# A change to a kernel

A Trainium2 kernel in raw Bass. Each change is traced through the code before it is run; then its result is given, and at the end why.

## The inputs

From the reference program:

~~~python
D_MODEL = 1024
BATCH = 1
SEQ = 256
DEPTH = 2
GRID_W = 64
D_GROUP = 256
N_GROUPS = 4
D_MIX = N_GROUPS * D_GROUP
HEAD_DIM = 64
CONV_A_WIDTH = 31
CONV_B_WIDTH = 3
SWA_Q_HEADS = D_GROUP // HEAD_DIM
SWA_KV_HEADS = 2
SWA_WINDOW = 128
SWA_BLOCK = 128
NA_HEADS = D_GROUP // HEAD_DIM
NA_KH_MAX = 8
NA_KW = 16
ROPE_THETA = 10000.0
EPS = 1e-6
NEG_INF = -1e30
SPLIT_SIZES = (
    D_GROUP, D_GROUP, D_GROUP,
    D_GROUP, D_GROUP, D_GROUP, D_GROUP,
    SWA_Q_HEADS * HEAD_DIM, SWA_KV_HEADS * HEAD_DIM,
    SWA_KV_HEADS * HEAD_DIM, D_GROUP,
    NA_HEADS * HEAD_DIM, NA_HEADS * HEAD_DIM,
    NA_HEADS * HEAD_DIM, D_GROUP,
)
D_IN = sum(SPLIT_SIZES)
D_MIX_2 = D_MODEL
FOX_WIDTH = D_MIX_2 // 4
DIL_WIDTH = D_MIX_2 // 4
HGRN_WIDTH = D_MIX_2 // 2
FOX_HEADS = FOX_WIDTH // HEAD_DIM
DIL_HEADS = DIL_WIDTH // HEAD_DIM
HGRN_EXPAND = 128
HGRN_HEADS = HGRN_WIDTH // HGRN_EXPAND
HGRN_VDIM = HGRN_WIDTH // HGRN_HEADS
HGRN_FDIM = HGRN_HEADS * HGRN_EXPAND
def setup_inputs(seed=0):
    out = dict(first_inputs(seed))
    for name, value in second_inputs(seed + 1).items():
        if name != "x":
            out[name + "_2"] = value
    return out
def setup_inputs(seed=0):
    import zlib
    import numpy as np
    out = dict(_drawn_inputs(seed))
    spreads = {}
    factors = {'conv_a_b': 4.641,
     'ln_a_g': 3.039,
     'ln_a_b': 8.0,
     'swa_sink': 8.0,
     'na_rpb': 5.955,
     'ffn1_norm_2': 4.644,
     'mix_norm_2': 4.104,
     'hgrn_lower_bounds_2': 31.968,
     'hgrn_out_norm_2': 22.678,
     'ffn2_norm_2': 5.581,
     'final_norm_2': 8.283}
    for name, (base, spread) in spreads.items():
        noise = np.random.default_rng([zlib.crc32(name.encode()), seed]).standard_normal(out[name].shape)
        drawn = base * np.exp(spread * noise) if base else spread * noise
        out[name] = jnp.asarray(drawn.astype(out[name].dtype))
    for name, factor in factors.items():
        out[name] = (out[name] * factor).astype(out[name].dtype)
    return out
~~~

## The kernel

This version passes the check below. Parts that the changes do not touch are left out, as marked.

~~~python
from contextlib import ExitStack
import numpy as np
import concourse.bass as bass
from concourse import mybir
F32 = mybir.dt.float32
F32R = mybir.dt.float32r
I32 = mybir.dt.int32
U8 = mybir.dt.uint8
ACT = mybir.ActivationFunctionType
ALU = mybir.AluOpType
X = mybir.AxisListType.X
P = 128
D = 1024
S = 256
KT = D // P
NT = S // P
DEPTH = 2
G = 256
HD = 64
NH = 4
# ... lines 21 to 23 left out
GRID_W = 64
GRID_ROWS = S // GRID_W
RPB_ROWS = 15
RPB_COLS = 31
NA_KW = 16
F = 2816
FT = F // P
RING = 3
# ... lines 32 to 40 left out
FF_COL = 3 * G
# ... lines 42 to 46 left out
NPROJ = 14
NWOUT = 4
LAYER_1 = NPROJ + NWOUT
FFN = FT + FT // 2
# ... lines 51 to 64 left out
C_ID, C_ROT1, C_SWAP, C_ROT2, C_COS, C_SIN, C_SWA, C_FOX, C_DIL, C_NA, C_FREQ, NCONST = (
    0, 128, 256, 384, 512, 768, 1024, 1536, 2048, 2560, 2624, 2626)
LEVELS = 7
# ... lines 68 to 95 left out
    for at, m in ((C_SWA, swa), (C_FOX, causal), (C_DIL, dil)):
# ... lines 97 to 109 left out
def stacks_kernel(nc, a, out):
    with ExitStack() as ctx:
# ... lines 112 to 115 left out
        def sem(name):
            return ctx.enter_context(nc.semaphore(name))
# ... lines 118 to 125 left out
        proj = sb("proj", [P, NPROJ, 2 * S])
# ... lines 127 to 130 left out
        tmp = sb("tmp", [P, 2 * S])
        y_f = sb("y_f", [P, 2 * S])
# ... lines 133 to 135 left out
        at_in = sb("at_in", [P, 2, NH, P])
        at_x = sb("at_x", [P, NH, P])
        cst = sb("cst", [P, NCONST])
        masks = sb("masks", [P, LEVELS + 1, P], U8)
        cos2 = sb("cos2", [P, S])
        sin2 = sb("sin2", [P, S])
# ... lines 142 to 147 left out
        sink_all = sb("sink_all", [P, DEPTH * NH])
        sink = sb("sink", [P, NH])
        foxb_all = sb("foxb_all", [NH, DEPTH])
        wff_all = sb("wff_all", [P, DEPTH, KT * NH])
# ... lines 152 to 158 left out
        minus_half = sb("minus_half", [P, 8])
# ... lines 160 to 163 left out
        bn_raw = sb("bn_raw", [P, NT, 6])
        bn = sb("bn", [P, NT, 2])
        ln_rstd = sb("ln_rstd", [P, NT])
# ... lines 167 to 171 left out
        conv_acc = wk[:, o1:o1 + 2 * S].rearrange("p (c w) -> p c w", c=2)
# ... lines 173 to 177 left out
        ident = cst[:, C_ID:C_ID + P]
# ... lines 179 to 187 stand in the diff
        big = psum("big", [P, 4, 512])
        mix = psum("mix", [P, 512])
        aux = psum("aux", [P, 512])
        scratch = nc.dram_tensor("rpb_rows", (DEPTH * NH * RPB_ROWS, P), F32)
        shifted = nc.dram_tensor("rpb_shifted", (DEPTH * NH * RPB_ROWS, GRID_W, GRID_W), F32).ap()
        raw_in = [sem(f"raw_in{r}") for r in range(RING)]
# ... lines 194 to 198 left out
        rows_in, const_in = sem("rows_in"), sem("const_in")
        rpb_a, rpb_b = sem("rpb_a"), sem("rpb_b")
# ... lines 201 to 204 left out
        par_ready = sem("par_ready")
# ... lines 206 to 212 stand in the diff
        xn_ready = sem("xn_ready")
# ... lines 214 to 222 left out
        aux_written, aux_read = sem("aux_written"), sem("aux_read")
# ... lines 224 to 228 left out
        conv_ready = sem("conv_ready")
# ... lines 230 to 242 left out
        ho_ready, hms_ready, hon_ready = sem("ho_ready"), sem("hms_ready"), sem("hon_ready")
# ... lines 244 to 250 left out
        def rows_of(w, l):
            return w.rearrange("l (k p) c -> p l k c", p=P)[:, l]
        block = ctx.enter_context(nc.Block())
        @block.sync
        def _(sp):
# ... lines 256 to 261 left out
            def mixer(base, l, w_in, w_out, order, cols, wout):
                for i, name in enumerate(order):
                    src = rows_of(w_in, l)[:, :, cols[name]:cols[name] + G]
                    dst = w_raw[:, i % RING, :].rearrange("p (k c) -> p k c", k=KT)
                    load(base, 0, i, (dst[:, 0:4], src[:, 0:4]), (dst[:, 4:8], src[:, 4:8]))
                for j, g in enumerate(wout):
                    src = rows_of(w_out, l)
                    dst = w_raw[:, (NPROJ + j) % RING, :].rearrange("p (k c) -> p k c", k=2)
                    load(base, 0, NPROJ + j, (dst[:, 0], src[:, 2 * g]), (dst[:, 1], src[:, 2 * g + 1]))
            def ffn(base, l, wg, wu, wd):
                def gate_up(b, i, col):
                    dst = w_raw[:, i % RING, :].rearrange("p (k c) -> p k c", k=KT)
                    load(b, 0, i, (dst[:, :, 0:P], rows_of(wg, l)[:, :, bass.ds(col, P)]),
                         (dst[:, :, P:G], rows_of(wu, l)[:, :, bass.ds(col, P)]))
                def down(b, i, tile):
                    dst = w_raw[:, i % RING, :].rearrange("p (k c) -> p k c", k=2)
                    src = wd.rearrange("l (k p) c -> p l k c", p=P)[:, l]
# ... lines 279 to 289 left out
            with sp.Fori(0, DEPTH) as l:
                mixer(l * LAYER_1, l, a["w_in"], a["w_out"], ORDER_1, COLS_1, WOUT_1)
            with sp.Fori(0, DEPTH) as l:
                base = l * LAYER_2 + BASE_2
# ... lines 294 to 300 stand in the diff
                sp.wait_ge(out_ready, t + 1)
                sp.dma_start(out[0, t * P:(t + 1) * P, :], x[:, t, :]).then_inc(stored, 16)
            sp.wait_ge(stored, 16 * NT)
        @block.scalar
        def _(act):
            links = [0]
            def link(ins):
                links[0] += 1
                ins.then_inc(act_chain, 1)
                act.wait_ge(act_chain, links[0])
# ... lines 311 to 313 left out
            def round_hi(base, base3, i):
                r = i % RING
                act.wait_ge(raw_in[r], (base3 + i // RING) * 32 + 32)
                act.wait_ge(slot_done, base + i + 1)
                nc.scalar.activation(w_hi[:, r, :], w_raw[:, r, :], ACT.Copy).then_inc(hi_ready, 1)
            def norm(k, gk):
                for t in range(NT):
                    act.wait_ge(x_ready, k * 2 + t + 1)
                    nc.scalar.activation(xn[:, t, :], x[:, t, :], ACT.Square,
                                         accum_out=ss[:, t:t + 1]).then_inc(ss_ready, 1)
                if gk is None:
                    return
                for b in range(4):
                    act.wait_ge(xT_ready, gk * 4 + b + 1)
                    nc.scalar.activation(h_tile(h_hi, b), bank(b), ACT.Copy).then_inc(hhi_ready, 1)
# ... lines 329 to 331 left out
            def gate_tanh(p, g):
                act.wait_ge(gate_done, g + 1)
                nc.scalar.activation(tanh[:], proj[:, p, :], ACT.Tanh, scale=0.5).then_inc(tanh_ready, 1)
# ... lines 335 to 344 left out
            def pt_copy(un, u, mx):
                act.wait_ge(pt_written, un + u + 3)
                act.wait_ge(mix_written, mx + 1)
# ... lines 348 to 368 stand in the diff
            lb = parB_all[:, :, B_LB:B_LB + 4]
            nc.scalar.activation(hss.rearrange("p (l c) -> p l c", l=2), lb, ACT.Exp).then_inc(setup_act, 1)
            act.wait_ge(setup_dve, 2)
            nc.scalar.activation(parB_all[:, :, B_A:B_A + 4], parB_all[:, :, B_A:B_A + 4], ACT.Ln)
            nc.scalar.activation(parB_all[:, :, B_C1:B_C1 + 4], parB_all[:, :, B_C1:B_C1 + 4], ACT.Ln,
# ... lines 374 to 389 stand in the diff
                    round_hi(base, base3, i + RING)
                    if name == "a_v":
                        act.wait_ge(pj_read, l * NPROJ + i + 3)
                        gate_tanh(i, l * GATES_1 + gates)
                        gates += 1
                    if name in ("c_z", "d_z", "b_z", "a_z"):
                        act.wait_ge(pj_read, l * NPROJ + i + 3)
# ... lines 397 to 405 left out
                act.wait_ge(gate_done, l * GATES_1 + GATES_1 + 1)
# ... lines 407 to 420 stand in the diff
                    nc.scalar.activation(tmp_act[parity][:, 0:S], pj[:, parity, 0:S], ACT.Silu)
# ... lines 422 to 426 left out
                with act.Fori(0, FFN_TURNS) as j:
                    for i in range(2, 8):
                        s = (i - 2) // 3
                        if (i - 2) % 3 < 2:
# ... lines 431 to 437 stand in the diff
                pb2, fb = l * PROJ_2, l * (2 * FT)
                act.wait_ge(par_ready, l + DEPTH + 1)
# ... lines 440 to 445 stand in the diff
                    round_hi(mb, mb3, i + RING)
                    own_copy = pb2 + (2 * NPROJ + 2 * 1 + FT + i + 1)
# ... lines 448 to 471 left out
                    if 0 <= lv <= LEVELS:
# ... lines 473 to 475 left out
                        for side, src in ((1, fwd), (0, rev)):
                            ins = nc.scalar.activation(
                                ex.rearrange("p (n s h) -> p n s h", s=2, h=half_n)[:, :, side],
                                src.rearrange("p (n s h) -> p n s h", s=2, h=half_n)[:, :, side], ACT.Exp)
                        ins.then_inc(exp_ready, 1)
                    if SC_2 <= i < SC_2 + 4:
# ... lines 482 to 488 stand in the diff
                        load_gain(l * 3 + 5)
                ffn(l * 3 + 5, mb + LAYER_1, mb3 + LAYER_1 // RING, fb + FT)
            norm(DEPTH * 3 + 3, None)
        @block.vector
        def _(dve):
            links = [0]
            def link(ins):
                links[0] += 1
                ins.then_inc(dve_chain, 1)
                dve.wait_ge(dve_chain, links[0])
# ... lines 499 to 502 left out
            def split_lo(base, i):
                r = i % RING
                dve.wait_ge(hi_ready, base + i + 1)
                v.tensor_tensor(w_lo[:, r, :], w_raw[:, r, :], w_hi[:, r, :].bitcast(F32),
                                ALU.subtract).then_inc(lo_ready, 1)
# ... lines 508 to 519 left out
            def norm(k, gk):
                for _, ins in scaled(k, xn):
                    ins.then_inc(xn_ready, 1)
                for b in range(4):
                    dve.wait_ge(hhi_ready, gk * 4 + b + 1)
                    v.tensor_tensor(h_tile(h_lo, b), bank(b), h_tile(h_hi, b).bitcast(F32),
                                    ALU.subtract).then_inc(h_ready, 1)
# ... lines 527 to 563 left out
            def rotate(n, q, cos, sin, width, out):
# ... lines 565 to 567 left out
                dve.wait_ge(aux_written, n + 1)
                v.tensor_tensor(tmp[:, 0:w].rearrange(view, s=S), aux[:, 0:w].rearrange(view, s=S),
                                sin.unsqueeze(1).to_broadcast(shape), ALU.mult).then_inc(aux_read, 1)
                link(v.tensor_tensor(out.rearrange(view, s=S), q.rearrange(view, s=S),
                                     cos.unsqueeze(1).to_broadcast(shape), ALU.mult))
                dve.wait_ge(aux_read, n + 2)
                v.tensor_tensor(out, out, tmp[:, 0:w], ALU.add).then_inc(qk_ready, 1)
            dve.wait_ge(x_in, 16)
            dve.sem_inc(x_ready, 2)
            dve.sem_inc(lo_ready, 3)
            dve.sem_inc(sc_read, 1)
            dve.sem_inc(mix_read, 1)
            dve.sem_inc(aux_read, 1)
# ... lines 581 to 594 stand in the diff
            link(v.tensor_copy(parB_all[:, :, 0:B_ROWS],
                               aux[:, 2 * P:2 * P + DEPTH * B_ROWS].rearrange("p (l c) -> p l c", l=DEPTH)))
# ... lines 597 to 601 left out
            v.tensor_tensor(raw[1], raw[1], t0, ALU.subtract).then_inc(setup_dve, 1)
            dve.wait_ge(setup_act, 1)
# ... lines 604 to 612 left out
            for l in range(DEPTH):
                v.tensor_scalar(parB_all[:, l, B_A:B_A + 4], lb[l], LB_FLOOR, LN_SPLIT, ALU.max, ALU.max)
                v.tensor_scalar(parB_all[:, l, B_C1:B_C1 + 4], lb[l], LB_FLOOR, LN_SPLIT, ALU.max, ALU.min)
# ... lines 616 to 641 stand in the diff
                base, un, ax = l * LAYER_1, l * 4, [0]
                AX = lambda: l * AUX_1 + ax[0]
                def step_aux():
                    n = AX()
                    ax[0] += 1
                    return n
                v.tensor_copy(parA[:], parA_all[:, l, :])
                for s_, h in enumerate(HORDER):
                    v.tensor_copy(sink[:, s_:s_ + 1], sink_all[:, bass.ds(l * NH + h, 1)])
# ... lines 651 to 656 stand in the diff
                    for j in range(j0, j1):
                        for c in range(2):
                            w = parA[:, A_CW + 2 * j + c:A_CW + 2 * j + c + 1]
                            src = conv_in[:, c, j:j + S]
# ... lines 661 to 672 left out
                ix = {n: i for i, n in enumerate(ORDER_1)}
                two = "p (c s) -> p c s"
                def gated_y(u, kt):
# ... lines 676 to 679 left out
                    dve.wait_ge(aux_written, n + 1)
                    v.scalar_tensor_tensor(out=yv, in0=aux[:, 0:2 * P].rearrange("p (c s) -> p c s", s=P), scalar=0.5,
                                           in1=g[:, :, cols], op0=ALU.mult, op1=ALU.mult).then_inc(aux_read, 1)
                    dve.wait_ge(aux_read, n + 2)
                    split_y(yv, kt, cols, yc_ready if u < 2 else yd_ready, l * 2 + u % 2 + 1)
                lnx = proj[:, ix["a_v"], :].rearrange("p (t c) -> p t c", t=NT)
                for i, name in enumerate(ORDER_1):
                    if i == 7:
# ... lines 688 to 705 stand in the diff
                        gates += 1
                        if name == "a_v":
                            v.scalar_tensor_tensor(out=conv_in[:, :, PAD_A:PAD_A + S], in0=tanh[:].rearrange(two, s=S),
                                                   scalar=1.0, in1=proj[:, ix["a_u"], :].rearrange(two, s=S),
                                                   op0=ALU.add, op1=ALU.mult).then_inc(gate_done, 1)
                            dve.wait_ge(gate_done, l * GATES_1 + gates + 1)
                        else:
                            v.scalar_tensor_tensor(out=proj[:, i, :], in0=tanh[:], scalar=1.0, in1=proj[:, i, :],
                                                   op0=ALU.add, op1=ALU.mult).then_inc(gate_done, 1)
                            dve.wait_ge(gate_done, l * GATES_1 + gates + 1)
                    if i == 4:
                        rotate(step_aux(), proj[:, ix["c_q"], :], cst[:, C_COS:C_COS + S], cst[:, C_SIN:C_SIN + S],
                               2, proj[:, ix["c_q"], :])
                    if i == 5:
                        rotate(step_aux(), proj[:, ix["c_kv"], 0:S], cst[:, C_COS:C_COS + S],
                               cst[:, C_SIN:C_SIN + S], 1, kc[:, 0, :])
# ... lines 722 to 751 left out
                    if name == "b_z":
# ... lines 753 to 755 left out
                        split_y(y_f[:].rearrange(two, s=S), 2, slice(0, S), yb_ready, l + 1)
                    if 2 <= i < 12:
# ... lines 758 to 763 stand in the diff
                for c in range(2):
                    ins = v.tensor_scalar(conv_acc[:, c], aux[:, c * S:(c + 1) * S], parA[:, A_LG + c:A_LG + c + 1],
                                          parA[:, A_LB + c:A_LB + c + 1], ALU.mult, ALU.add)
                    ins.then_inc(aux_read if c else ln_half, 1)
                dve.wait_ge(aux_read, n + 2)
                dve.wait_ge(ln_half, l + 1)
                dve.sem_inc(ln_ready, 1)
                dve.wait_ge(ln_tanh, l + 1)
                ca = conv_acc.rearrange("p c w -> p (c w)")
                link(v.scalar_tensor_tensor(out=ca, in0=tanh[:], scalar=1.0, in1=ca, op0=ALU.add, op1=ALU.mult))
                link(v.scalar_tensor_tensor(out=y_f[:], in0=ca, scalar=0.25, in1=proj[:, ix["a_z"], :],
# ... lines 775 to 787 stand in the diff
                    link(v.tensor_tensor(yv, tmp_act[parity][:, 0:S], tmp_act[parity][:, S:2 * S], ALU.mult))
                    hi, lo = y_hi[:, g % 4, :], y_lo[:, g % 4, :]
                    link(v.tensor_copy(hi, yv))
                    v.tensor_tensor(lo, yv, hi.bitcast(F32), ALU.subtract).then_inc(prod_ready, 1)
# ... lines 792 to 794 left out
                with dve.Fori(0, FFN_TURNS) as j:
                    relink()
                    for i in range(2, 8):
                        s = (i - 2) // 3
                        if (i - 2) % 3 < 2:
                            g = 2 + 2 * s + (i - 2) % 3
# ... lines 801 to 807 stand in the diff
                base = l * LAYER_2 + BASE_2
# ... lines 809 to 812 left out
                v.tensor_tensor(wff_lo[:], wff_all[:, l, :], wff_hi[:].bitcast(F32), ALU.subtract).then_inc(par_ready, 1)
                pj2, fb = l * PROJ_2 + DEPTH * NPROJ, l * (2 * FT)
# ... lines 815 to 820 stand in the diff
                    n = l * AUX_2 + DEPTH * AUX_1 + ax2[0] - 1
                    dve.wait_ge(aux_written, n + 1)
                    dve.sem_inc(dve_step, 1)
                    return n
                def plain_y(u, kt):
                    next_aux()
                    cols = slice((u % 2) * P, (u % 2 + 1) * P)
                    src = aux[:, 0:2 * P].rearrange("p (c s) -> p c s", s=P)
                    split_y(src, kt, cols, yc_ready if u < 2 else yd_ready, l * 2 + 2 * DEPTH + u % 2 + 1)
                    dve.sem_inc(aux_read, 1)
# ... lines 831 to 845 left out
                for i, name in enumerate(ORDER_2):
# ... lines 847 to 907 left out
                    if 0 <= u < 4:
                        at = (C_FOX if u < 2 else C_DIL) + (u % 2) * S
# ... lines 910 to 919 left out
                for t in range(NT):
                    next_aux()
                    o = fwd[:, t * 512:(t + 1) * 512]
                    v.tensor_copy(o, aux[:]).then_inc(aux_read, 1)
                    dve.wait_ge(aux_read, l * AUX_2 + DEPTH * AUX_1 + ax2[0] + 1)
# ... lines 925 to 927 left out
                dve.sem_inc(ho_ready, 1)
                split_lo(mb, NPROJ + RING)
# ... lines 930 to 936 stand in the diff
                    dve.wait_ge(aux_read, l * AUX_2 + DEPTH * AUX_1 + ax2[0] + 1)
# ... lines 938 to 944 stand in the diff
            for _, ins in scaled(DEPTH * 3 + 3, x):
                ins.then_inc(out_ready, 1)
        @block.gpsimd
        def _(pool):
            g = nc.gpsimd
            links = [0]
            def link(ins):
                links[0] += 1
                ins.then_inc(pool_chain, 1)
                pool.wait_ge(pool_chain, links[0])
# ... lines 955 to 957 left out
            def inverse_root(out_, sums, scratch_, count, n, ready):
                link(g.tensor_scalar(scratch_, sums, 1.0 / count, EPS, ALU.mult, ALU.add))
                g.tensor_tensor(out_, scratch_, minus_half[:, 0:n], ALU.pow).then_inc(ready, 1)
            def norm(k):
                for t in range(NT):
                    c = slice(t, t + 1)
# ... lines 964 to 973 stand in the diff
            pool.wait_ge(rpb_b, 16)
# ... lines 975 to 984 stand in the diff
                            :, bass.ds(l * (NH * RPB_ROWS) + (h * RPB_ROWS + 7 - r), GRID_ROWS), :]
                        dst = na_bias[(r % 2) * GRID_W:(r % 2 + 1) * GRID_W, r // 2, s_, :]
                        pool.dma_start(dst.rearrange("p (a b) -> p a b", b=GRID_W), src).then_inc(bias_in, 16)
                pool.wait_ge(bias_in, l * 256 + 256)
                nb = na_bias.rearrange("p t h (a b) -> p (t h a) b", b=GRID_W)
                g.tensor_tensor(nb, nb, cst[:, C_NA:C_NA + GRID_W].unsqueeze(1).to_broadcast([P, 32, GRID_W]),
                                ALU.add).then_inc(bias_ready, 1)
# ... lines 992 to 998 stand in the diff
                norm(l * 3 + 4)
                for lv in range(LEVELS):
# ... lines 1001 to 1006 left out
                    g.tensor_tensor(f[:, :, 1], f[:, :, 1], f[:, :, 0, hn - 1:hn].to_broadcast(shape),
                                    ALU.add).then_inc(fr_ready, 1)
                pool.wait_ge(ho_ready, l + DEPTH + 1)
                pool.sem_inc(pool_step, 1)
# ... lines 1011 to 1014 left out
        def _(pe):
            t_ = nc.tensor
# ... lines 1017 to 1024 left out
            def project(base, i, q, bank, kind, between=None):
                hi, lo = slot(i, KT)
                pe.wait_ge(lo_ready, base + i + 4)
                pe.wait_ge(pj_read, q + 1)
                for half in range(2):
                    if half and between:
                        between()
                    fm = kind == "FM" or (kind == "KV" and half == 0)
                    if fm:
                        o = pj[:, bank, half * S:(half + 1) * S]
                        for kt in range(KT):
                            c = slice(half * P, (half + 1) * P)
                            ins = product(o, hi[:, kt, c], lo[:, kt, c], h_hi[:, kt, :], h_lo[:, kt, :],
                                          kt == 0, kt == KT - 1)
                        continue
                    for t in (range(NT) if kind == "KV" else [half]):
                        c = slice(P, G) if kind == "KV" else slice(0, G)
                        n = P if kind == "KV" else G
                        at = S + t * P if kind == "KV" else t * G
                        for kt in range(KT):
                            tt = slice(t * P, (t + 1) * P)
                            ins = product(pj[:, bank, at:at + n], h_hi[:, kt, tt], h_lo[:, kt, tt],
                                          hi[:, kt, c], lo[:, kt, c], kt == 0, kt == KT - 1)
                ins.then_inc(slot_done, 1)
            def tm_sum(base, i, first, last, kts, between=None):
                hi, lo = slot(i, 2)
                for b in range(4):
                    if b == 2 and between:
                        between()
                    t, half = b // 2, b % 2
                    for kk in range(2):
                        tt = slice(t * P, (t + 1) * P)
                        c = slice(half * 512, (half + 1) * 512)
                        ins = product(big[:, b, :], y_hi[:, kts + kk, tt], y_lo[:, kts + kk, tt],
                                      hi[:, kk, c], lo[:, kk, c], first and kk == 0, last and kk == 1)
                    if last and b < 3:
                        ins.then_inc(acc_done, 1)
                ins.then_inc(slot_done, 1)
                if last:
                    pe.wait_ge(slot_done, base + i + 4)
                    pe.sem_inc(acc_done, 1)
            def norm(k, gk):
                for b in range(4):
                    if b % 2 == 0:
                        pe.wait_ge(xn_ready, gk * 2 + b // 2 + 1)
                    for j in range(4):
                        kt = (b % 2) * 4 + j
                        ins = t_.transpose(big[:, b, j * P:(j + 1) * P], xn[:, b // 2, kt * P:(kt + 1) * P], ident)
                    ins.then_inc(xT_ready, 1)
                pe.wait_ge(h_ready, gk * 4 + 4)
# ... lines 1075 to 1109 left out
            with pe.Fori(0, DEPTH) as l:
                base, un = l * LAYER_1, l * 4
                n_aux = [0]
                ix = {n: i for i, n in enumerate(ORDER_1)}
                def aux_free():
                    pe.wait_ge(aux_read, l * AUX_1 + n_aux[0] + 1)
                    n_aux[0] += 1
                pe.wait_ge(par_ready, l + 1)
                norm(l, l)
                for i, name in enumerate(ORDER_1):
                    kind = {"c_kv": "KV", "d_v": "TM"}.get(name, "FM")
                    def second_key():
# ... lines 1122 to 1136 stand in the diff
                        pe.wait_ge(pj_read, l * NPROJ + ix[src] + 3)
                        for c in range(2 if i == 4 else 1):
                            ins = t_.matmul(aux[:, c * S:(c + 1) * S], rot1, proj[:, ix[src], c * S:(c + 1) * S],
                                            start=True, stop=True)
                        ins.then_inc(aux_written, 1)
                    u = i - SC_1
                    if 0 <= u < 4:
                        def half(b, h):
                            return b[(h % 2) * HD:(h % 2 + 1) * HD]
                        if u < 2:
                            pe.wait_ge(aux_read, l * AUX_1 + 4)
# ... lines 1148 to 1162 left out
                    if 0 <= u - 3 < 4:
                        aux_free()
                        pe.wait_ge(mix_read, l * 4 + u - 3 + 2)
# ... lines 1166 to 1184 stand in the diff
                project(base, 1, q + 1, 1, "FM")
# ... lines 1186 to 1207 left out
            with pe.Fori(0, DEPTH) as l:
# ... lines 1209 to 1212 left out
                mb, mq, n_aux2, ax0 = base + FFN, q2 + FT, [0], l * AUX_2 + DEPTH * AUX_1
# ... lines 1214 to 1216 left out
                def aux_free():
                    pe.wait_ge(aux_read, ax0 + n_aux2[0] + 1)
                    n_aux2[0] += 1
# ... lines 1220 to 1225 left out
                for i, name in enumerate(ORDER_2):
# ... lines 1227 to 1273 left out
                    if i in (7, 8):
                        aux_free()
                        src = ix["dq" if i == 7 else "dk"]
# ... lines 1277 to 1281 left out
                    if 0 <= u - 3 < 4:
# ... lines 1283 to 1286 left out
                        ins.then_inc(aux_written, 1)
                def hgrn_out(t):
                    aux_free()
                    for h in range(NH):
                        vh = [proj[:, ix["hi0"] + h // 2, tk * S + (h % 2) * P:tk * S + (h % 2 + 1) * P] for tk in range(2)]
                        o = aux[:, h * P:(h + 1) * P]
                        if t == 1:
                            t_.matmul(o, at_x[:, h, :], vh[0], start=True, stop=False, skip_group_check=True)
                        ins = t_.matmul(o, at_in[:, t, h, :], vh[t], start=t == 0, stop=True, skip_group_check=True)
                    ins.then_inc(aux_written, 1)
                def w_out(j, between=None):
                    grp = WOUT_2[j]
                    pe.wait_ge(lo_ready, mb + NPROJ + j + 4)
                    sem_, value = [(yc_ready, l * 2 + 2 * DEPTH + 2), (yd_ready, l * 2 + 2 * DEPTH + 2),
# ... lines 1301 to 1308 stand in the diff
                    aux_free()
# ... lines 1310 to 1313 left out
                    ins.then_inc(aux_written, 1)
# ... lines 1315 to 1320 left out
def kernel(**inputs):
# ... lines 1322 to 1324 left out
    consts, masks = constants()
# ... lines 1326 to 1344 left out
~~~

## The check

Each version is built for the chip and then run in the instruction-level simulator with its race detector on. The run must end, and the outputs must be finite and agree with the reference within bounds. A version can fail by a data race, a semaphore race, a deadlock, NaN or inf, wrong values, a read of memory that it has not written, or a refusal by the build. The simulator fills memory that was never written with NaN and refuses most reads of bytes that still belong to an earlier tile.

## Change 1, to the kernel above

~~~diff
--- before.py
+++ after.py
@@ -179,9 +179,11 @@
         rot1 = cst[:, C_ROT1:C_ROT1 + P]
         swap = cst[:, C_SWAP:C_SWAP + P]
         rot2 = cst[:, C_ROT2:C_ROT2 + P]
-        pos_i = proj[:, 0, 0:S].bitcast(I32)
-        angle, turns = proj[:, 1, 0:S], proj[:, 2, 0:S]
-        masks_in = proj[:, 4:6, :].rearrange("p a b -> p (a b)").rearrange("p (m t) -> p m t", t=P)
+        padded = y_f[0:DEPTH * NH * RPB_ROWS, 0:P]
+        pos_i = y_f[:, S:2 * S].bitcast(I32)
+        part_of = y_f[:, 0:S].rearrange("p (a b) -> p a b", b=P)
+        angle, turns = at_x[:, 0:2, :], at_x[:, 2:4, :]
+        masks_in = at_in[:].rearrange("p a b c -> p (a b) c")
         FIRST_CONSTS = 16 * 3
         CONSTS = 16 * (5 + DEPTH)
         pj = psum("pj", [P, 2, 512])
@@ -206,7 +208,8 @@
         dve_chain = sem("dve_chain")
         act_chain = sem("act_chain")
         pool_chain = sem("pool_chain")
-        setup_act, setup_dve, setup_pool = sem("setup_act"), sem("setup_dve"), sem("setup_pool")
+        setup_act, setup_dve = sem("setup_act"), sem("setup_dve")
+        angles_ready, sines_ready = sem("angles_ready"), sem("sines_ready")
         x_ready = sem("x_ready")
         ss_ready = sem("ss_ready")
         rstd_ready = sem("rstd_ready")
@@ -294,7 +297,7 @@
                 ffn(base, l, a["ffn1_w_gate_2"], a["ffn1_w_up_2"], a["ffn1_w_down_2"])
                 mixer(base + FFN, l, a["w_in_2"], a["w_out_2"], ORDER_2, COLS_2, WOUT_2)
                 ffn(base + FFN + LAYER_1, l, a["ffn2_w_gate_2"], a["ffn2_w_up_2"], a["ffn2_w_down_2"])
-            for r in range(RING):
+            for r in range(RING - 1):
                 sp.wait_ge(lo_ready, SLOTS + r + 1)
                 sp.sem_inc(raw_in[r], 32)
             for t in range(NT):
@@ -348,21 +351,22 @@
                 nc.scalar.activation(pT[:], big[:, 2:4, :].rearrange("p a b -> p (a b)"), ACT.Copy).then_inc(pt_read, 1)
             def load_gain(k):
                 act.dma_start(gain[:], a["gains"][k].partition_broadcast(P)).then_inc(gain_in, 16)
+            def load_rest():
+                act.dma_start(cst[:, C_COS:NCONST], a["consts"][:, C_COS:NCONST]).then_inc(const_in, 16)
+                act.dma_start(pos_i, a["positions_2"][0].partition_broadcast(P)).then_inc(const_in, 16)
+                for dst, src in (
+                        (masks_in, a["masks"]),
+                        (sink_all[:], a["swa_sink"].rearrange("l h -> (l h)").partition_broadcast(P)),
+                        (foxb_all[:], a["fox_forget_bias_2"].rearrange("l h -> h l"))):
+                    act.dma_start(dst, src, allow_slow_non_contiguous=True).then_inc(const_in, 16)
+                for l in range(DEPTH):
+                    act.dma_start(wff_all[:, l, :].rearrange("p (k c) -> p k c", k=KT),
+                                  rows_of(a["w_in_2"], l)[:, :, FF_COL:FF_COL + NH]).then_inc(const_in, 16)
             act.dma_start(x[:], a["x"][0].rearrange("(t p) d -> p t d", p=P)).then_inc(x_in, 16)
             act.dma_start(rows[0:A_ROWS, 0:DEPTH, :], a["rows_1"].rearrange("l r p -> r l p")).then_inc(rows_in, 16)
             act.dma_start(rows[0:DEPTH * B_ROWS, DEPTH, :], a["rows_2"]).then_inc(rows_in, 16)
             act.dma_start(cst[:, 0:C_COS], a["consts"][:, 0:C_COS]).then_inc(rows_in, 16)
             load_gain(0)
-            act.dma_start(cst[:, C_COS:NCONST], a["consts"][:, C_COS:NCONST]).then_inc(const_in, 16)
-            act.dma_start(pos_i, a["positions_2"][0].partition_broadcast(P)).then_inc(const_in, 16)
-            for dst, src in (
-                    (masks_in, a["masks"]),
-                    (sink_all[:], a["swa_sink"].rearrange("l h -> (l h)").partition_broadcast(P)),
-                    (foxb_all[:], a["fox_forget_bias_2"].rearrange("l h -> h l"))):
-                act.dma_start(dst, src, allow_slow_non_contiguous=True).then_inc(const_in, 16)
-            for l in range(DEPTH):
-                act.dma_start(wff_all[:, l, :].rearrange("p (k c) -> p k c", k=KT),
-                              rows_of(a["w_in_2"], l)[:, :, FF_COL:FF_COL + NH]).then_inc(const_in, 16)
             act.sem_inc(pj_read, 2)
             act.sem_inc(pt_read, 1)
             act.wait_ge(setup_dve, 1)
@@ -374,16 +378,15 @@
                                  scale=1.0 / LN_SPLIT)
             nc.scalar.activation(parB_all[:, :, B_L1M:B_L1M + 4], parB_all[:, :, B_L1M:B_L1M + 4],
                                  ACT.Ln).then_inc(setup_act, 1)
-            for i in range(RING):
+            for i in range(RING - 1):
                 round_hi(0, 0, i)
-            act.wait_ge(setup_dve, 3)
-            nc.scalar.activation(sin2[:], sin2[:], ACT.Sin)
-            nc.scalar.activation(cos2[:], cos2[:], ACT.Sin).then_inc(setup_act, 1)
+            load_rest()
             with act.Fori(0, DEPTH) as l:
                 relink()
                 base, base3, un = l * LAYER_1, l * (LAYER_1 // RING), l * 4
                 act.wait_ge(par_ready, l + 1)
                 norm(l, l)
+                round_hi(base, base3, RING - 1)
                 gates = 0
                 for i, name in enumerate(ORDER_1):
                     copy_out(base, i, i)
@@ -407,14 +410,18 @@
                 act.wait_ge(ln_ready, l + 1)
                 nc.scalar.activation(tanh[:], conv_acc.rearrange("p c w -> p (c w)"), ACT.Tanh,
                                      scale=0.5).then_inc(ln_tanh, 1)
-                for j in range(1, NWOUT):
+                for j in range(1, NWOUT - 1):
                     round_hi(base, base3, NPROJ + j + RING)
+            act.wait_ge(angles_ready, 1)
+            nc.scalar.activation(sin2[:], sin2[:], ACT.Sin)
+            nc.scalar.activation(cos2[:], cos2[:], ACT.Sin).then_inc(sines_ready, 1)
             norm(DEPTH, None)
             act.wait_ge(x_ready, 2 * DEPTH + 4)
             load_gain(DEPTH + 1)
             def ffn(k, base, base3, pbase):
                 norm(k, k - 1)
                 load_gain(k + 1)
+                round_hi(base, base3, RING - 1)
                 def evacuate(b, pb, i, g, parity):
                     act.wait_ge(slot_done, b + i + 4)
                     act.wait_ge(prod_ready, pb + g + 1)
@@ -431,7 +438,6 @@
                             g = 2 + 2 * s + (i - 2) % 3
                             evacuate(base + 6 * j, pbase + 4 * j, i, g, g % 2)
                         round_hi(base + 6 * j, base3 + 2 * j, i + RING)
-                round_hi(base, base3, FFN - 1 + RING)
             with act.Fori(0, DEPTH) as l:
                 relink()
                 base, base3 = l * LAYER_2 + BASE_2, l * (LAYER_2 // RING) + BASE_2 // RING
@@ -440,6 +446,7 @@
                 ffn(l * 3 + 3, base, base3, fb)
                 norm(l * 3 + 4, l * 3 + 3)
                 mb, mb3, un = base + FFN, base3 + FFN // RING, l * 4 + 8
+                round_hi(mb, mb3, RING - 1)
                 gates = 0
                 for i, name in enumerate(ORDER_2):
                     copy_out(mb, i, i)
@@ -482,7 +489,7 @@
                         softmax_exp(un, i - SC_2, False)
                     if SC_2 + 1 <= i < SC_2 + 5:
                         pt_copy(un, i - SC_2 - 1, l * 4 + 8 + i - SC_2 - 1)
-                for jj in range(NWOUT):
+                for jj in range(NWOUT - 1):
                     round_hi(mb, mb3, NPROJ + jj + RING)
                     if jj == 0:
                         act.wait_ge(mix_written, l * 4 + 8 + 5)
@@ -581,14 +588,11 @@
             dve.sem_inc(gate_done, 1)
             dve.sem_inc(prod_ready, 2)
             dve.sem_inc(xq_ready, 1)
-            v.memset(minus_half[:], -0.5).then_inc(setup_pool, 1)
             for c in range(2):
                 v.memset(conv_in[:, c, 0:PAD_A], 0.0)
                 v.memset(conv_in[:, c, PAD_A + S:WA], 0.0)
                 v.memset(cb_in[:, c, 0:1], 0.0)
                 v.memset(cb_in[:, c, S + 1:S + 2], 0.0)
-            v.memset(at_in[:, 0], 0.0)
-            link(v.memset(at_in[:, 1], 0.0))
             dve.wait_ge(par_T, 1)
             for l in range(DEPTH):
                 v.tensor_copy(parA_all[:, l, :], aux[:, l * P:l * P + A_ROWS])
@@ -616,26 +620,11 @@
                 v.tensor_scalar(parB_all[:, l, B_KS:B_KS + 4], lb[l], -0.5, 0.5, ALU.mult, ALU.add)
                 ins = v.tensor_scalar(parB_all[:, l, B_L1M:B_L1M + 4], lb[l], -1.0, 1.0, ALU.mult, ALU.add)
             ins.then_inc(setup_dve, 1)
-            dve.wait_ge(const_in, CONSTS)
-            v.tensor_copy(masks[:], masks_in)
-            link(v.tensor_copy(angle, pos_i))
-            link(v.tensor_scalar(angle, angle, cst[:, C_FREQ:C_FREQ + 1], None, ALU.mult))
-            for dst, quarter in ((sin2, 0.0), (cos2, 0.25)):
-                link(v.tensor_scalar(turns, angle, 1.0 / (2 * np.pi), quarter, ALU.mult, ALU.add))
-                link(v.tensor_scalar(turns, turns, 12582912.0, None, ALU.add))
-                link(v.tensor_scalar(turns, turns, -12582912.0, None, ALU.add))
-                link(v.scalar_tensor_tensor(out=dst[:], in0=turns, scalar=-6.28125, in1=angle, op0=ALU.mult, op1=ALU.add))
-                for part in (-0.0019350051879882812, -3.0199159819e-07):
-                    link(v.scalar_tensor_tensor(out=dst[:], in0=turns, scalar=part, in1=dst[:], op0=ALU.mult, op1=ALU.add))
-                link(v.tensor_scalar(dst[:], dst[:], 2 * np.pi * quarter, None, ALU.add))
-                link(v.tensor_scalar(dst[:], dst[:], 3.1415925, -3.1415925, ALU.min, ALU.max))
-            dve.sem_inc(setup_dve, 1)
             dve.wait_ge(setup_act, 2)
             la, c1 = parB_all[:, :, B_A:B_A + 4], parB_all[:, :, B_C1:B_C1 + 4]
             link(v.tensor_tensor(la, la, c1, ALU.add))
             link(v.tensor_tensor(c1, parB_all[:, :, B_L1M:B_L1M + 4], la, ALU.subtract))
-            dve.wait_ge(rpb_b, 16)
-            for i in range(RING):
+            for i in range(RING - 1):
                 split_lo(0, i)
             with dve.Fori(0, DEPTH) as l:
                 relink()
@@ -651,6 +640,7 @@
                 link(v.memset(bn_raw[:], 0.0))
                 v.tensor_scalar(parA[:, A_CW:A_CB], parA[:, A_CW:A_CB], 0.5, None, ALU.mult).then_inc(par_ready, 1)
                 norm(l, l)
+                split_lo(base, RING - 1)
                 def own(i):
                     dve.wait_ge(pj_read, l * NPROJ + i + 3)
                 def taps(j0, j1):
@@ -688,18 +678,6 @@
                         n = step_aux()
                         dve.wait_ge(aux_written, n + 1)
                         v.tensor_copy(kc[:, 1, :], aux[:, 0:S]).then_inc(aux_read, 1)
-                    if i == 13:
-                        n = step_aux()
-                        dve.wait_ge(aux_written, n + 1)
-                        for t in range(NT):
-                            link(v.bn_stats(bn_raw[:, t, :], aux[:, t * S:(t + 1) * S]))
-                            link(v.bn_aggr(bn[:, t, :], bn_raw[:, t, :]))
-                        v.tensor_copy(ln_rstd[:], bn[:, :, 1]).then_inc(ho_ready, 1)
-                        dve.wait_ge(hms_ready, l + 1)
-                        for t in range(NT):
-                            ins = v.tensor_scalar(lnx[:, t, :], aux[:, t * S:(t + 1) * S], bn[:, t, 0:1],
-                                                  ln_rstd[:, t:t + 1], ALU.subtract, ALU.mult)
-                        ins.then_inc(aux_read, 1)
                     split_lo(base, i + RING)
                     if name in ("a_v", "c_z", "d_z", "b_z", "a_z"):
                         dve.wait_ge(tanh_ready, l * GATES_1 + gates + 1)
@@ -758,6 +736,17 @@
                         taps((i - 2) * TAPS_A // 10, (i - 1) * TAPS_A // 10)
                     if i == 11:
                         dve.sem_inc(conv_ready, 1)
+                n = step_aux()
+                dve.wait_ge(aux_written, n + 1)
+                for t in range(NT):
+                    link(v.bn_stats(bn_raw[:, t, :], aux[:, t * S:(t + 1) * S]))
+                    link(v.bn_aggr(bn[:, t, :], bn_raw[:, t, :]))
+                v.tensor_copy(ln_rstd[:], bn[:, :, 1]).then_inc(ho_ready, 1)
+                dve.wait_ge(hms_ready, l + 1)
+                for t in range(NT):
+                    ins = v.tensor_scalar(lnx[:, t, :], aux[:, t * S:(t + 1) * S], bn[:, t, 0:1],
+                                          ln_rstd[:, t:t + 1], ALU.subtract, ALU.mult)
+                ins.then_inc(aux_read, 1)
                 split_lo(base, NPROJ + RING)
                 n = step_aux()
                 dve.wait_ge(aux_written, n + 1)
@@ -775,13 +764,15 @@
                                             op0=ALU.mult, op1=ALU.mult))
                 split_y(y_f[:].rearrange(two, s=S), 0, slice(0, S), ya_ready, l + 1)
                 assert ax[0] == AUX_1
-                for j in range(1, NWOUT):
+                for j in range(1, NWOUT - 1):
                     split_lo(base, NPROJ + j + RING)
                 add_to_x(l, 1.0)
+            dve.wait_ge(sines_ready, 1)
             for _, ins in scaled(DEPTH, x):
                 ins.then_inc(x_ready, 1)
             def ffn(k, section, base, pjb, pb):
                 norm(k, k - 1)
+                split_lo(base, RING - 1)
                 def activation(pj_n, g, parity):
                     dve.wait_ge(pj_read, pj_n + 3)
                     yv = y_f[:, parity * S:(parity + 1) * S]
@@ -801,7 +792,6 @@
                             activation(pjb + 4 * j + g, g, g % 2)
                         split_lo(base + 6 * j, i + RING)
                 relink()
-                split_lo(base, FFN - 1 + RING)
                 add_to_x(section, 0.5)
             with dve.Fori(0, DEPTH) as l:
                 relink()
@@ -815,6 +805,7 @@
                 ffn(l * 3 + 3, l * 3 + DEPTH, base, pj2, fb)
                 norm(l * 3 + 4, l * 3 + 3)
                 mb, un, ax2 = base + FFN, l * 4 + 2 * 4, [0]
+                split_lo(mb, RING - 1)
                 ix = {n: i for i, n in enumerate(ORDER_2)}
                 def next_aux():
                     ax2[0] += 1
@@ -930,7 +921,6 @@
                 dve.wait_ge(hms_ready, l + DEPTH + 1)
                 v.tensor_tensor(fwd.rearrange("p (g e) -> p g e", e=P), fwd.rearrange("p (g e) -> p g e", e=P),
                                 hrs.unsqueeze(2).to_broadcast([P, 8, P]), ALU.mult).then_inc(hon_ready, 1)
-                split_lo(mb, NPROJ + 1 + RING)
                 for q in range(2):
                     next_aux()
                     v.tensor_tensor(y_f[:], aux[:], proj[:, ix["hg0"] + q, :], ALU.mult).then_inc(aux_read, 1)
@@ -938,7 +928,7 @@
                     split_y(y_f[:].rearrange("p (c s) -> p c s", s=S), 4 + 2 * q, slice(0, S),
                             yh_ready, l * 2 + q + 1)
                 assert ax2[0] == AUX_2, ax2
-                for j in (2, 3):
+                for j in (1, 2):
                     split_lo(mb, NPROJ + j + RING)
                 add_to_x(l * 3 + DEPTH + 1, 1.0)
                 ffn(l * 3 + 5, l * 3 + DEPTH + 2, mb + LAYER_1, pj2 + FT + NPROJ, fb + FT)
@@ -964,10 +954,27 @@
                     pool.wait_ge(ss_ready, k * 2 + t + 1)
                     pool.sem_inc(pool_step, 1)
                     inverse_root(rstd[:, c], ss[:, c], ms[:, c], D, 1, rstd_ready)
-            padded = tmp[0:DEPTH * NH * RPB_ROWS, 0:P]
-            g.memset(padded, 0.0).then_inc(setup_pool, 1)
-            pool.wait_ge(setup_pool, 2)
-            pool.dma_start(tmp[0:DEPTH * NH * RPB_ROWS, 48:48 + RPB_COLS],
+            link(g.memset(minus_half[:], -0.5))
+            norm(0)
+            pool.wait_ge(const_in, CONSTS)
+            g.tensor_copy(masks[:], masks_in)
+            sin_, cos_ = (b[:].rearrange("p (a b) -> p a b", b=P) for b in (sin2, cos2))
+            link(g.tensor_copy(angle, pos_i.rearrange("p (a b) -> p a b", b=P)))
+            g.memset(at_in[:], 0.0)
+            link(g.tensor_scalar(angle, angle, cst[:, C_FREQ:C_FREQ + 1], None, ALU.mult))
+            for dst, quarter in ((sin_, 0.0), (cos_, 0.25)):
+                link(g.tensor_scalar(turns, angle, 1.0 / (2 * np.pi), quarter, ALU.mult, ALU.add))
+                link(g.tensor_scalar(turns, turns, 12582912.0, None, ALU.add))
+                link(g.tensor_scalar(turns, turns, -12582912.0, None, ALU.add))
+                link(g.tensor_copy(dst, angle))
+                for part in (-6.28125, -0.0019350051879882812, -3.0199159819e-07):
+                    link(g.tensor_scalar(part_of, turns, part, None, ALU.mult))
+                    link(g.tensor_tensor(dst, dst, part_of, ALU.add))
+                link(g.tensor_scalar(dst, dst, 2 * np.pi * quarter, None, ALU.add))
+                link(g.tensor_scalar(dst, dst, 3.1415925, -3.1415925, ALU.min, ALU.max))
+            pool.sem_inc(angles_ready, 1)
+            link(g.memset(padded, 0.0))
+            pool.dma_start(padded[:, 48:48 + RPB_COLS],
                            a["na_rpb"].rearrange("l h r c -> (l h r) c")).then_inc(rpb_a, 16)
             pool.wait_ge(rpb_a, 16)
             pool.dma_start(scratch.ap(), padded).then_inc(rpb_b, 16)
@@ -975,10 +982,8 @@
             pool.dma_start(shifted, bass.AP(scratch, 63, [[P, DEPTH * NH * RPB_ROWS], [-1, GRID_W], [1, GRID_W]])
                            ).then_inc(rpb_a, 16)
             pool.wait_ge(rpb_a, 32)
-            pool.wait_ge(const_in, CONSTS)
             with pool.Fori(0, DEPTH) as l:
                 relink()
-                norm(l)
                 for s_, h in enumerate(HORDER):
                     for r in range(GRID_ROWS):
                         src = shifted.rearrange("n c k -> c n k")[
@@ -992,7 +997,7 @@
                 pool.wait_ge(ho_ready, l + 1)
                 pool.sem_inc(pool_step, 1)
                 inverse_root(ln_rstd[:], ln_rstd[:], ms, 1.0, NT, hms_ready)
-            norm(DEPTH)
+                norm(l + 1)
             with pool.Fori(0, DEPTH) as l:
                 relink()
                 norm(l * 3 + 3)
@@ -1122,15 +1127,7 @@
                         aux_free()
                         pe.wait_ge(qk_ready, l * 2 + 2)
                         t_.matmul(aux[:, 0:S], swap, kc[:, 0, :], start=True, stop=True).then_inc(aux_written, 1)
-                    def conv_to_tm():
-                        aux_free()
-                        pe.wait_ge(conv_ready, l + 1)
-                        for t in range(NT):
-                            for c in range(2):
-                                at = t * S + c * P
-                                ins = t_.transpose(aux[:, at:at + P], conv_acc[:, c, t * P:(t + 1) * P], ident)
-                        ins.then_inc(aux_written, 1)
-                    project(base, i, l * NPROJ + i, i % 2, kind, {7: second_key, 13: conv_to_tm}.get(i))
+                    project(base, i, l * NPROJ + i, i % 2, kind, second_key if i == 7 else None)
                     if i in (4, 5):
                         aux_free()
                         src = "c_q" if i == 4 else "c_kv"
@@ -1166,19 +1163,27 @@
                         for c in range(2):
                             ins = t_.transpose(aux[:, c * P:(c + 1) * P], o_tm[:, c * P:(c + 1) * P], ident)
                         ins.then_inc(aux_written, 1)
+                def conv_to_tm():
+                    aux_free()
+                    pe.wait_ge(conv_ready, l + 1)
+                    for t in range(NT):
+                        for c in range(2):
+                            at = t * S + c * P
+                            ins = t_.transpose(aux[:, at:at + P], conv_acc[:, c, t * P:(t + 1) * P], ident)
+                    ins.then_inc(aux_written, 1)
+                def ln_to_fm():
+                    aux_free()
+                    lnx = proj[:, ix["a_v"], :].rearrange("p (t c) -> p t c", t=NT)
+                    for t in range(NT):
+                        for c in range(2):
+                            at = c * S + t * P
+                            ins = t_.transpose(aux[:, at:at + P], lnx[:, t, c * P:(c + 1) * P], ident)
+                    ins.then_inc(aux_written, 1)
                 for j, grp in enumerate(WOUT_1):
                     sem_, per = [(ya_ready, 1), (yb_ready, 1), (yc_ready, 2), (yd_ready, 2)][grp]
                     pe.wait_ge(sem_, l * per + per)
                     pe.wait_ge(lo_ready, base + NPROJ + j + 4)
-                    tm_sum(base, NPROJ + j, j == 0, j == NWOUT - 1, 2 * grp)
-                    if j == 0:
-                        aux_free()
-                        lnx = proj[:, ix["a_v"], :].rearrange("p (t c) -> p t c", t=NT)
-                        for t in range(NT):
-                            for c in range(2):
-                                at = c * S + t * P
-                                ins = t_.transpose(aux[:, at:at + P], lnx[:, t, c * P:(c + 1) * P], ident)
-                        ins.then_inc(aux_written, 1)
+                    tm_sum(base, NPROJ + j, j == 0, j == NWOUT - 1, 2 * grp, {0: conv_to_tm, 1: ln_to_fm}.get(j))
             def ffn(k, base, q, pb):
                 norm(k, k - 1)
                 project(base, 0, q, 0, "FM")
@@ -1301,8 +1306,8 @@
                                    (yh_ready, l * 2 + 1), (yh_ready, l * 2 + 2)][grp]
                     pe.wait_ge(sem_, value)
                     tm_sum(mb, NPROJ + j, j == 0, j == NWOUT - 1, 2 * grp, between)
-                hgrn_out(0)
-                w_out(0, lambda: hgrn_out(1))
+                w_out(0, lambda: hgrn_out(0))
+                hgrn_out(1)
                 w_out(1)
                 pe.wait_ge(hon_ready, l + 1)
                 for q in range(2):
~~~

### Trace

1. The diff, hunk by hunk.
   - Scratch names: `padded` moves from `tmp` to `y_f`; `pos_i` and `part_of` take the `y_f` halves; `angle`/`turns` go to `at_x`, `masks_in` to `at_in`.
   - Semaphores: `setup_pool` goes; `angles_ready` and `sines_ready` arrive.
   - SP: the closing `raw_in` increments fall from 3 to 2.
   - ACT: seven `const_in` DMAs move into `load_rest()`, called after two `round_hi` calls; the third ring slot is rounded after each norm that feeds a projection; the Sin pair moves behind the first loop.
   - DVE: the `minus_half` and `at_in` memsets, the angle block, the `const_in` wait and the `rpb_b` wait leave; the third split follows each norm; the layer-norm block moves behind the projection loop.
   - Pool: takes `minus_half`, masks and angles; `norm(0)` leaves the loop and `norm(l + 1)` ends its body.
   - PE: `conv_to_tm` and `ln_to_fm` become callbacks inside `tm_sum`; `hgrn_out` calls shift.

2. Shapes of the new scratch. `at_in` is [128, 2, 4, 128], so "p (a b) c" gives 8 rows of 128, matching `masks` with LEVELS + 1 = 8. `at_x[:, 0:2, :]` and `[:, 2:4, :]` are 256 elements each, matching S. `padded` covers 2·4·15 = 120 partitions by 128 columns. No capacity grows. Pool touches only SBUF here, which its ports allow.

3. Ring bookkeeping. Does any slot index get skipped? Preamble: 0 and 1. After the norm: 2. Projection loop: `i + RING` gives 3 to 16. Index 17 is the `NPROJ + RING` split on DVE, with ACT's corresponding call in omitted lines. Then j = 1, 2 give 18 and 19, slots 0 and 1 of the next layer, whose index 2 is 20. LAYER_1 = 18, so this is contiguous. FFN = 22 + 11 = 33; the removed `FFN - 1 + RING` was 35, which is index 2 of the following section, now done as `RING - 1` there. In the second mixer, j = 0..2 on ACT gives 17..19, matching DVE's 17, 18, 19. At the end only two surplus slots are split, matching SP's `range(RING - 1)`. The sequence stays aligned.

4. PE callbacks. Could `conv_to_tm` inside `tm_sum` j = 0 lock against DVE? DVE reaches its layer-norm block after i = 13, needing `aux_written` from that callback. PE needs `conv_ready`, incremented at i == 11 in the DVE loop, and an `aux_read` count. Afterwards DVE splits index 17, which needs slot 14 retired, meaning the end of that same `tm_sum`; the callback is issued before that and waits on nothing from index 17. For j = 1, PE needs `lo_ready` of base + 19: with 3 preset that is 16 splits, indices 0 to 15, already made in the loop. `ln_to_fm` then waits for DVE's release of aux, which precedes the split of 17. Aux turn order is convolution, then layer norm, on both sides. No cycle appears.

5. Sin handoff. Pool raises `angles_ready` after its linked chain; ACT waits 1, writes `sin2`, `cos2` and raises `sines_ready`; DVE waits 1 before raising the `x_ready` that second-stage work needs. Pool's `norm(2)` at the end of its l = 1 trip needs ACT's `ss_ready` from `norm(DEPTH)`, which stands after the Sin calls. Pool's `angles_ready` is long past by then, so nothing loops.

6. The removed `dve.wait_ge(const_in, CONSTS)`. That wait covered more than masks and angles. Which bytes of the seven DMAs does DVE still read? `sink_all` is loaded by `load_rest` under `const_in`, and DVE's loop still does
   `v.tensor_copy(sink[:, s_:s_ + 1], sink_all[:, bass.ds(l * NH + h, 1)])`
   directly after `relink()` and the `parA` copy, before `par_ready` and before `norm(l, l)`. Rotation also reads `cst[:, C_COS:C_COS + S]` at i == 4.

7. Is another path ordering `sink_all`? DVE's waits before the first copy, its own `dve_chain` apart, are `x_in`, `par_T`, `setup_act` 1 and 2, and, in `split_lo(0, 0)` and `split_lo(0, 1)`, `hi_ready` 1 and 2. ACT raises `setup_act` 2 before its `round_hi` calls, and `hi_ready` 2 by `round_hi(0, 0, 1)`. `load_rest()` stands after both. So every ACT increment that DVE has observed precedes even the issue of the `sink_all` DMA. Pool's `pool.wait_ge(const_in, CONSTS)` follows `norm(0)`, and DVE has not yet waited on anything Pool raises after it. The Trainium skill's DMA page says only the full completion count shows that the data has landed.

8. Could an unseen line hold such a wait? The region from the `setup_act` 2 wait to the sink copies is printed whole in the hunk and its neighbours. The omitted setup lines before it, the 597 to 601 and 604 to 612 groups, precede the `setup_dve` increment that ACT waits for before `load_rest`; a `const_in` wait placed there would instead stall both. `relink` is omitted, but the chain bookkeeping it names also ran in the old code beside an explicit `const_in` wait. On the printed lines, the l = 0 copies of `sink_all` are unordered with the DMA write.

9. Timing at the first trip. After `hi_ready` 2, ACT issues cst, positions and masks, then `sink_all`, with completion around 2 µs each by the skill's fixed cost. DVE has one fp32 subtraction over a slot (KT·G = 2048 elements, about 2.3 µs) and the small copies before it. The read falls near or before landing; it may see NaN filling. The missing order is present on every schedule, whichever bytes come back.

10. Other places. The `y_f` padding is read by the Pool DMA to `scratch` while DVE later writes `y_f` at `b_z`; with `rpb_b` removed from DVE, ordering rests on `bias_ready` users in omitted lines. The `C_COS` read at i == 4 has the same missing wait as step 6. `at_in` is cleared after the masks copy on the same Pool queue with a link between them.

11. Weighing. Deadlock and slot counts close. The certain fault met first is the `sink_all` copy on DVE against its ACT-queue DMA, with the rotation tables behind it. NaN values could follow, but the forecast is that the race detector reports an unordered DMA write and DVE read.

Verdict before the run: it fails with a data race (chance of passing: 6 in 100).

### Result

The version read memory that it had not written, or went out of bounds.

~~~text
RuntimeError: Attempt to read data for sbuf tensor sink_all (id: 34) accessed memory that's uninitialized
~~~

## Trying a fix

Steps 6 and 7 found it: `sink_all` (id 34) is the tensor that DVE copies before `load_rest` has landed. Waiting for `CONSTS` before DVE's first loop also orders `C_COS`; step 10's `y_f` padding likewise needs `rpb_b` again, placed at `i == 7`.

~~~diff
--- before.py
+++ after.py
@@ -627,4 +627,5 @@
             for i in range(RING - 1):
                 split_lo(0, i)
+            dve.wait_ge(const_in, CONSTS)
             with dve.Fori(0, DEPTH) as l:
                 relink()
@@ -679,4 +680,5 @@
                         dve.wait_ge(aux_written, n + 1)
                         v.tensor_copy(kc[:, 1, :], aux[:, 0:S]).then_inc(aux_read, 1)
+                        dve.wait_ge(rpb_b, 16)
                     split_lo(base, i + RING)
                     if name in ("a_v", "c_z", "d_z", "b_z", "a_z"):
~~~

`CONSTS` is 16 * 7, and `load_rest` issues seven DMAs, so the wait is met in full. ACT reaches `load_rest` after `hi_ready` 2 without DVE's splits of slots 0 and 1, so no cycle forms; `par_ready` passes the order on. Pool reaches `rpb_b` from `norm(0)` and `const_in`, independent of DVE's turn at `i == 7`. The remaining risk is a hidden race in the moved scratch or a left-out slot count. Chance of passing: 77 in 100.

The patched version passed the check.

The run confirms that the `CONSTS` wait cures the refused read; the patched version was not run on a chip. It adds more order than needed: layer 0's `par_ready` now waits for all seven loads, giving up their overlap with the first norm. On the printed lines, loading `sink_all` early under a completion count that DVE awaits before the copies, and waiting for `CONSTS` at `i == 4`, would keep it. "likewise needs `rpb_b` again" is unproven: it guesses at left-out lines.

## Why change 1 failed

The rule comes from the check: a version can fail by a read of memory that it has not written. DVE's `dve.wait_ge(const_in, CONSTS)`, which stood ahead of its first loop, protected its copies from `sink_all` before the change.

A chip could be harmed too: the Trainium skill's DMA page says only the full completion count shows that data has landed, so DVE could copy stale sinks.

The trace in hindsight. Steps 6 to 8 reach the cause. Step 11 misnamed the failure: "the forecast is that the race detector reports an unordered DMA write and DVE read". It assumed that the detector speaks before the read is refused. Step 9 had put the read "near or before landing" and offered only NaN, although the check lists a read of unwritten memory as its own failure and `sink_all` has no other printed writer.

Step 9 also stopped short of the sum. The constants DMA ahead carries 2114 columns, 1,082,368 bytes if 4 bytes each, about 2.5 µs at 436 GB/s, plus about 2 µs fixed. DVE's one remaining split takes about 2.3 µs. By that estimate the bytes would land after the read. Steps 7 and 9, and the forecast of the try, also place the issue of the DMAs after `hi_ready` 2, which the code does not show: that increment fires when the activation completes, while ACT's sequencer may issue the DMAs once the activation is dispatched. The DMAs can therefore start while activations are still queued or running, which narrows the margin of the estimate above, so the estimate alone does not settle the outcome. The missing wait is the same either way.

The second fault, the rotation's `C_COS` read in steps 6 and 10, has no ordering wait on the printed lines of the failing text, and no run tested it alone; in the patched version the same wait before the loop closes it. Step 10 left `y_f` open. The patched version adds an `rpb_b` wait there, so its pass does not tell whether the left-out lines already held that order.

To carry over. When a load is moved later and a wait that covered several loads is removed, list every reader of each loaded buffer, on that engine and on any engine that took its order from that wait, and find the wait that still orders each one. For an unordered first read of a buffer with one writer, estimate which of the two runs first: if the read does, the simulator can refuse it as uninitialized instead of reporting a race.
